# Output projection of the second layer: the bias of the last row tile's last column block moves onto the tensor engine, and its two consumers read PSUM directly

A Trainium2 kernel in raw Bass, reviewed for correctness before it was run.

## The reference

~~~python
import jax, jax.numpy as jnp
from jax import lax
import numpy as np
D_MODEL = 2048
BATCH = 1
SEQ = 256
DEPTH = 2
N_MIXERS = 2
N_HEADS = 16
HEAD_DIM = D_MODEL // N_HEADS
ATTN_WIDTH = N_HEADS * HEAD_DIM
MOBA_BLOCK = 256
MOBA_TOPK = 3
Q_CHUNK = 8
ROPE_THETA = 10000.0
CONV_WIDTH = D_MODEL
CONV_K = 31
RMS_EPS = 1e-6
LN_EPS = 1e-5
NEG = -1e30
N_ATTN_LAYERS = (DEPTH + 1) // 2
N_CONV_LAYERS = DEPTH // 2
kernel_name = "hybrid_moba_conformer_sandwich"
def rms_norm(x, g):
    xf = x.astype(jnp.float32)
    y = xf * lax.rsqrt(jnp.mean(xf * xf, axis=-1, keepdims=True) + RMS_EPS)
    return (y * g.astype(jnp.float32)).astype(x.dtype)
def layer_norm(x, g, b):
    xf = x.astype(jnp.float32)
    mu = jnp.mean(xf, axis=-1, keepdims=True)
    var = jnp.mean(jnp.square(xf - mu), axis=-1, keepdims=True)
    y = (xf - mu) * lax.rsqrt(var + LN_EPS)
    return (y * g.astype(jnp.float32) + b.astype(jnp.float32)).astype(x.dtype)
def apply_rope(t):
    s, d = t.shape[2], t.shape[3]
    half = d // 2
    inv_freq = 1.0 / (ROPE_THETA ** (jnp.arange(half, dtype=jnp.float32) * 2.0 / d))
    ang = jnp.arange(s, dtype=jnp.float32)[:, None] * inv_freq[None, :]
    cos, sin = jnp.cos(ang), jnp.sin(ang)
    tf = t.astype(jnp.float32)
    t1, t2 = tf[..., :half], tf[..., half:]
    return jnp.concatenate([t1 * cos - t2 * sin, t2 * cos + t1 * sin], axis=-1).astype(t.dtype)
def moba_attention(q, k, v):
    b, h, s, d = q.shape
    nb = -(-s // MOBA_BLOCK)
    pad = nb * MOBA_BLOCK - s
    kp = jnp.pad(k, ((0, 0), (0, 0), (0, pad), (0, 0)))
    vp = jnp.pad(v, ((0, 0), (0, 0), (0, pad), (0, 0)))
    k_blk = kp.reshape(b, h, nb, MOBA_BLOCK, d)
    v_blk = vp.reshape(b, h, nb, MOBA_BLOCK, d)
    k_mean = jnp.mean(k_blk.astype(jnp.float32), axis=3)
    scale = d ** -0.5
    q_blk = jnp.arange(s) // MOBA_BLOCK
    gate = jnp.einsum('bhsd,bhnd->bhsn', q.astype(jnp.float32), k_mean)
    past = jnp.arange(nb)[None, :] < q_blk[:, None]
    gate = jnp.where(past, gate, NEG)
    kk = min(MOBA_TOPK, nb)
    _, sel = lax.top_k(gate, kk)
    sel_valid = sel < q_blk[:, None]
    b_idx = jnp.arange(b)[:, None, None, None]
    h_idx = jnp.arange(h)[None, :, None, None]
    n_chunks = s // Q_CHUNK
    def chunk(c):
        start = c * Q_CHUNK
        qc = lax.dynamic_slice_in_dim(q, start, Q_CHUNK, axis=2)
        selc = lax.dynamic_slice_in_dim(sel, start, Q_CHUNK, axis=2)
        validc = lax.dynamic_slice_in_dim(sel_valid, start, Q_CHUNK, axis=2)
        j = start // MOBA_BLOCK
        k_own = lax.dynamic_index_in_dim(k_blk, j, axis=2, keepdims=False)
        v_own = lax.dynamic_index_in_dim(v_blk, j, axis=2, keepdims=False)
        k_sel = k_blk[b_idx, h_idx, selc]
        v_sel = v_blk[b_idx, h_idx, selc]
        s_own = jnp.einsum('bhqd,bhkd->bhqk', qc, k_own).astype(jnp.float32) * scale
        s_sel = jnp.einsum('bhqd,bhqnkd->bhqnk', qc, k_sel).astype(jnp.float32) * scale
        qpos = start + jnp.arange(Q_CHUNK)
        kpos = j * MOBA_BLOCK + jnp.arange(MOBA_BLOCK)
        s_own = jnp.where(kpos[None, :] <= qpos[:, None], s_own, NEG)
        s_sel = jnp.where(validc[..., None], s_sel, NEG)
        scores = jnp.concatenate(
            [s_own, s_sel.reshape(b, h, Q_CHUNK, kk * MOBA_BLOCK)], axis=-1)
        p = jax.nn.softmax(scores, axis=-1).astype(v.dtype)
        p_own = p[..., :MOBA_BLOCK]
        p_sel = p[..., MOBA_BLOCK:].reshape(b, h, Q_CHUNK, kk, MOBA_BLOCK)
        return (jnp.einsum('bhqk,bhkd->bhqd', p_own, v_own)
                + jnp.einsum('bhqnk,bhqnkd->bhqd', p_sel, v_sel))
    outs = lax.map(chunk, jnp.arange(n_chunks))
    return outs.transpose(1, 2, 0, 3, 4).reshape(b, h, s, d)
def moba_mixer(hn, w_in, w_out):
    b, s, _ = hn.shape
    proj = hn @ w_in
    q, k, v, z = jnp.split(proj, 4, axis=-1)
    to_heads = lambda t: t.reshape(b, s, N_HEADS, HEAD_DIM).transpose(0, 2, 1, 3)
    q, k, v = apply_rope(to_heads(q)), apply_rope(to_heads(k)), to_heads(v)
    o = moba_attention(q, k, v).transpose(0, 2, 1, 3).reshape(b, s, ATTN_WIDTH)
    return (o * jax.nn.silu(z)) @ w_out
def conformer_mixer(hn, w_in, b_in, w_dw, b_dw, ln_g, ln_b, w_out, b_out):
    proj = hn @ w_in
    ab = proj[..., :2 * CONV_WIDTH] + b_in
    z = proj[..., 2 * CONV_WIDTH:]
    a, g = jnp.split(ab, 2, axis=-1)
    u = a * jax.nn.sigmoid(g)
    u = lax.conv_general_dilated(
        u, w_dw[:, None, :].astype(u.dtype), window_strides=(1,),
        padding=((CONV_K - 1, 0),), dimension_numbers=('NWC', 'WIO', 'NWC'),
        feature_group_count=CONV_WIDTH) + b_dw
    u = jax.nn.silu(layer_norm(u, ln_g, ln_b))
    return (u * jax.nn.silu(z)) @ w_out + b_out
def setup_inputs(seed: int = 0) -> dict:
    key = jax.random.key(seed)
    ks = jax.random.split(key, 16)
    f32 = jnp.float32
    nrm = lambda k, shape, scale: jax.random.normal(k, shape, f32) * scale
    return {
        "x": nrm(ks[0], (BATCH, SEQ, D_MODEL), 1.0),
        "pre_norm_g": 1.0 + nrm(ks[1], (DEPTH, D_MODEL), 0.05),
        "post_norm_g": 1.0 + nrm(ks[2], (DEPTH, D_MODEL), 0.05),
        "attn_w_in": nrm(ks[3], (N_ATTN_LAYERS, D_MODEL, 4 * ATTN_WIDTH), D_MODEL ** -0.5),
        "attn_w_out": nrm(ks[4], (N_ATTN_LAYERS, ATTN_WIDTH, D_MODEL), ATTN_WIDTH ** -0.5),
        "conv_w_in": nrm(ks[5], (N_CONV_LAYERS, D_MODEL, 3 * CONV_WIDTH), D_MODEL ** -0.5),
        "conv_b_in": nrm(ks[6], (N_CONV_LAYERS, 2 * CONV_WIDTH), 0.02),
        "conv_w_dw": nrm(ks[7], (N_CONV_LAYERS, CONV_K, CONV_WIDTH), CONV_K ** -0.5),
        "conv_b_dw": nrm(ks[8], (N_CONV_LAYERS, CONV_WIDTH), 0.02),
        "conv_ln_g": 1.0 + nrm(ks[9], (N_CONV_LAYERS, CONV_WIDTH), 0.05),
        "conv_ln_b": nrm(ks[10], (N_CONV_LAYERS, CONV_WIDTH), 0.02),
        "conv_w_out": nrm(ks[11], (N_CONV_LAYERS, CONV_WIDTH, D_MODEL), CONV_WIDTH ** -0.5),
        "conv_b_out": nrm(ks[12], (N_CONV_LAYERS, D_MODEL), 0.02),
    }
def reference(x, pre_norm_g, post_norm_g, attn_w_in, attn_w_out, conv_w_in, conv_b_in,
              conv_w_dw, conv_b_dw, conv_ln_g, conv_ln_b, conv_w_out, conv_b_out):
    for i in range(DEPTH):
        hn = rms_norm(x, pre_norm_g[i])
        li = i // N_MIXERS
        if i % N_MIXERS == 0:
            y = moba_mixer(hn, attn_w_in[li], attn_w_out[li])
        else:
            y = conformer_mixer(hn, conv_w_in[li], conv_b_in[li], conv_w_dw[li], conv_b_dw[li],
                                conv_ln_g[li], conv_ln_b[li], conv_w_out[li], conv_b_out[li])
        x = x + rms_norm(y, post_norm_g[i])
    return x
_drawn_inputs = setup_inputs
def setup_inputs(seed=0):
    import zlib
    import numpy as np
    out = dict(_drawn_inputs(seed))
    spreads = {}
    factors = {'conv_b_in': 4.332, 'conv_ln_b': 4.847}
    for name, (base, spread) in spreads.items():
        noise = np.random.default_rng([zlib.crc32(name.encode()), seed]).standard_normal(out[name].shape)
        drawn = base * np.exp(spread * noise) if base else spread * noise
        out[name] = __import__('jax').numpy.asarray(drawn.astype(out[name].dtype))
    for name, factor in factors.items():
        out[name] = (out[name] * factor).astype(out[name].dtype)
    return out
~~~

## The kernel before

This version passed the check below.

Parts that the change does not touch are left out, as marked.

~~~python
import numpy as np
from contextlib import ExitStack
import concourse.bass as bass
from concourse import mybir
P = 128
SEQ = 256
D = 2048
MT = SEQ // P
KT = D // P
NCOL = 512
SL_K = 2
SLICES = KT // SL_K
RING = 4
LOADS = 4
G = 4
NG = D // NCOL
HALF = 64
TAPS = 31
PAD = TAPS - 1
UW = PAD + SEQ
SCALE = float(P) ** -0.5
RMS_EPS = 1e-6
LN_EPS = 1e-5
S_QKVZ = 0
S_OUT0 = S_QKVZ + 4 * NG * SLICES
S_AG = S_OUT0 + NG * SLICES
S_Z = S_AG + 2 * NG * SLICES
S_OUT1 = S_Z + NG * SLICES
V_PRE0, V_PRE1, V_BA, V_BG, V_BDW, V_LNG, V_LNB = range(0, 7 * KT, KT)
NPRE = 2 * KT
NVEC = 5 * KT
ROOT_AT = 27
STAT_AT = 25
ROWS_AT = (7, 9, 11, 23)
LEAD = 2
SPLIT_AFTER = ((), (), (2,), (3,), (4, 5), (6,), (7, 8), (9,))
FINE = 2
SQUARES_AFTER = (1, 2, 3, 5)
STAGED = 4
OUT_PARTS = ([slice(c, c + NCOL) for c in range(0, D, NCOL)],
             [slice(0, 768), slice(768, 1408), slice(1408, 1792), slice(1792, D)])
BLK = 32
BIASED_AT = {(0, 20): 1, (1, 14): 2, (2, 9): 3, (3, 5): 4, (4, 2): 5, (4, 26): 6, (5, 22): 7}
GLU_AT = {(0, 25): 1, (1, 19): 2, (2, 14): 3, (3, 10): 4, (4, 7): 5, (5, 1): 6, (5, 27): 7}
# ... lines 45 to 48 left out
FINAL_AT = (0, 4, 8, 10)
SILU_AT = (1, 6)
# ... lines 51 to 54 left out
TURN_Q, TURN_K = 15, 24
SCORES_AT = 26
TURN_P, VALUES_AT, GATE_ROWS_AT, TURN_U, SPLIT_U = 2, 4, 7, 8, 13
DW_ROWS = TAPS * KT // 4
def build(nc, x, pre_g, post_g, w_in0, w_out0, w_in1, b_in, w_dw, b_dw, ln_g, ln_b, w_out1, b_out,
          rope_cos, rope_sin, identity, causal, out):
    f32, f32r = mybir.dt.float32, mybir.dt.float32r
    ALU, ACT, AX = mybir.AluOpType, mybir.ActivationFunctionType, mybir.AxisListType
    ctx = ExitStack()
    with ctx:
        def sem(name):
            return ctx.enter_context(nc.semaphore(name))
        arena = ctx.enter_context(nc.sbuf_tensor("arena", [P, 207 * 256], f32))
        KB = 1024
# ... lines 69 to 81 left out
        A = 80 * KB
# ... lines 83 to 85 left out
        B = 112 * KB
# ... lines 87 to 90 left out
        z_row1 = at("z_row1", B + 16 * KB, [P, MT, D])
        y1 = at("y1", B, [P, MT, D])
        zT = at("zT", B, [P, KT - G, SEQ])
        gpost1 = at("gpost1", A + 16 * KB, [P, D])
        bout = at("bout", A + 24 * KB, [P, D])
        Dr = 144 * KB
        q_row = at("q_row", Dr, [P, MT, NCOL])
# ... lines 98 to 102 left out
        junk0 = at("junk0", Dr + 12 * KB, [P, NCOL])
        y0 = at("y0", Dr, [P, MT, D])
        ag_row = at("ag_row", Dr, [P, 2, MT, NCOL])
        sig = at("sig", Dr + 8 * KB, [P, 2, 2, SEQ])
        u_pad = at("u_pad", Dr + 12 * KB, [P, KT, UW])
        junk2 = at("junk2", B, [P, NCOL])
        yg1 = at("yg1", A, [P, MT, D])
        vT_hi = at("vT_hi", Dr, [P, KT, SEQ], f32r)
        vT_lo = at("vT_lo", Dr + 16 * KB, [P, KT, SEQ], f32r)
        C = 176 * KB
        v_row = at("v_row", C, [P, MT, NCOL])
        z_row = at("z_row", C + 4 * KB, [P, MT, NCOL])
        u_row = at("u_row", C + 8 * KB, [P, MT, NCOL])
        pT = at("pT", C + 12 * KB, [P, G, 3 * P])
        cT = at("cT", C, [P, KT, SEQ])
        uT = at("uT", C + 27 * KB, [P, G, SEQ])
        junk1 = at("junk1", C + 16 * KB, [P, NCOL])
        vec_rows = at("vec_rows", C, [NVEC, P])
        dw_rows = at("dw_rows", C + 512, [DW_ROWS, 4, P])
        pre_rows = at("pre_rows", C + 2 * KB + 512, [NPRE, P])
        vec = at("vec", C + 20 * KB, [P, NPRE + NVEC])
        taps = at("taps", C + 20 * KB + 512, [P, TAPS * KT])
        cos_t = at("cos_t", C + 22 * KB + 512, [P, MT, P])
        sin_t = at("sin_t", C + 23 * KB + 512, [P, MT, P])
        ident = at("ident", C + 24 * KB + 512, [P, P])
        mask = at("mask", C + 25 * KB, [P, P])
        small = at("small", C + 25 * KB + 512, [P, 128])
        idle = at("idle", C + 26 * KB + 512, [P, P], mybir.dt.bfloat16)
        ssq = small[:, 2:10].rearrange("p (m n) -> p m n", m=MT)
        mean_sq = small[:, 10:12]
        mean_sum = small[:, 0:2]
        mean_part = small[:, 110:112]
        w_first = [(at(f"w_first_hi{i}", off, [P, SL_K, NCOL], f32r), at(f"w_first_lo{i}", off + 4 * KB, [P, SL_K, NCOL], f32r))
                   for i, off in enumerate((C, C + 8 * KB, Dr + 16 * KB, Dr + 24 * KB))]
        rms = [small[:, 12 + 2 * i:14 + 2 * i] for i in range(4)]
        row_max = small[:, 20:28].rearrange("p (h m) -> p h m", h=G)
        neg_max = small[:, 28:36].rearrange("p (h m) -> p h m", h=G)
        row_sum = small[:, 36:44].rearrange("p (h m) -> p h m", h=G)
        inv_sum = small[:, 44:52].rearrange("p (h m) -> p h m", h=G)
        bn = small[:, 52:100].rearrange("p (m n s) -> p m n s", m=MT, n=NG)
        mv = small[:, 100:104].rearrange("p (m s) -> p m s", m=MT)
        rstd = small[:, 104:106]
        var_eps = small[:, 106:108]
        m_half = small[:, 108:110]
        acc = ctx.enter_context(nc.psum_tensor("acc", [P, 2, MT, NCOL], f32))
        X = [ctx.enter_context(nc.psum_tensor(f"X{i}", [P, NCOL], f32)) for i in range(4)]
        raw_ready = [sem(f"raw_ready{i}") for i in range(LOADS)]
        hi_ready = [sem(f"hi_ready{i}") for i in range(RING)]
        lo_ready = [sem(f"lo_ready{i}") for i in range(RING)]
# ... lines 152 to 168 left out
        gpost0_in = sem("gpost0_in")
        bcast1_in = sem("bcast1_in")
        vec_T = sem("vec_T")
        vec_ready = sem("vec_ready")
# ... lines 173 to 199 left out
        tap_ready = sem("tap_ready")
        conv_step = sem("conv_step")
        conv_done = sem("conv_done")
        masked = sem("masked")
        cR_done = sem("cR_done")
        c_ready = sem("c_ready")
        bn_ready = sem("bn_ready")
        mv_ready = sem("mv_ready")
        var_ready = sem("var_ready")
        rstd_ready = sem("rstd_ready")
        stat_ready = sem("stat_ready")
        centred = sem("centred")
        norm_ready = sem("norm_ready")
        zT_done = sem("zT_done")
        z_turned = sem("z_turned")
        silu_ready = sem("silu_ready")
        t_ready = sem("t_ready")
        vhi_ready, vlo_ready = sem("vhi_ready"), sem("vlo_ready")
        y_ready = sem("y_ready")
        yg_ready = sem("yg_ready")
        o_ready = sem("o_ready")
        row0_done = sem("row0_done")
        part_ready = sem("part_ready")
        row1_done = sem("row1_done")
        stored = sem("stored")
        def conv_bank(e):
            return X[1 + e % 2]
        def out0_bank(n, m):
            return X[2 + m][:] if n == 2 else acc[:, n % 2, m]
        block = ctx.enter_context(nc.Block())
        def cols(w):
            return w.rearrange("(t p) n -> p t n", p=P)
        def rounds(first, it, per, s):
            in_loop = first == S_AG and not isinstance(it, int)
            shift = RING if in_loop or first + s >= S_AG + RING else 0
            return it * (per // RING) + (first + s - shift) // RING + 1
        def apart(first, it, s):
            return first == S_AG and isinstance(it, int) and it == 0 and s < RING
        def hi_of(first, it, s):
            return w_first[s][0][:] if apart(first, it, s) else w_hi[:, s % RING]
        def lo_of(first, it, s):
            return w_first[s][1][:] if apart(first, it, s) else w_lo[:, s % RING]
        def units(h, m):
            return SLICES + (RING * m + h + 1 if h < RING else RING + h + 1)
        def x_chunk(h):
            return h if h < 4 else 2 + h // 2
        def of_tile(t, even, pair, count):
            return (even, t // 2 + 1) if t % 2 == 0 else (pair, count)
        def loaded(first, it, per, s):
# ... lines 249 to 253 left out
        def _(sp):
# ... lines 255 to 266 left out
            def x_load(first, last):
                c = slice(first * SEQ, (last + 1) * SEQ)
                sp.dma_start(xrow[:, :, c], xv[:, :, c]).then_inc(x_in[x_chunk(first)], 16)
            def w_load(n, first, last, done):
                k = 2 * SL_K * n
                sp.dma_start(raw[:, n, first:last + 1], wv[:, k + first:k + last + 1, 0:NCOL]).then_inc(done, 16)
            sp.dma_start(ident[:], identity).then_inc(ident_in, 16)
            x_load(0, 0)
            w_load(0, 0, 0, tile_in[0])
# ... lines 276 to 301 left out
            for j in range(16):
                n, part = OUT0_ORDER[2 * j]
                load(S_OUT0, 0, 32, j, w_out0[0], n * NCOL, part // 2)
                if j == 3:
                    sp.wait_ge(w_used[RING - 1], rounds(S_OUT0, 0, 0, -1))
                    sp.dma_start(gpost0[:], post_g[0:1].to_broadcast([P, D])).then_inc(gpost0_in, 16)
            def pair_load(i, j):
                    u = S_AG // 2 + j
# ... lines 310 to 323 left out
            for j in range(8):
                pair_load(0, j)
                if j == 6:
                    sp.wait_ge(w_used[RING - 1], rounds(S_OUT0, 0, 0, 4 * SLICES - 1))
                    sp.dma_start(brow[:], b_in[0:1].to_broadcast([P, 2 * D])).then_inc(bias_in, 16)
            with sp.Fori(1, NG) as i:
                for j in range(8):
# ... lines 331 to 334 left out
            for j in range(16):
                n, part = OUT1_ORDER[2 * j]
                load(S_OUT1, 0, 32, j, w_out1[0], n * NCOL, part // 2)
                if j == 5:
                    sp.wait_ge(w_used[RING - 1], rounds(S_OUT1, 0, 0, -1))
                    sp.dma_start(gpost1[:], post_g[1:2].to_broadcast([P, D])).then_inc(bcast1_in, 16)
                    sp.dma_start(bout[:], b_out[0:1].to_broadcast([P, D])).then_inc(bcast1_in, 16)
            ov = out.rearrange("b (m p) n -> p (b m) n", p=P)
            n = 0
# ... lines 344 to 350 left out
        def _(pe):
            def row_products(first, s, m, hi, lo):
                par = ((first + s) // SLICES) % 2
                a, rows = acc[:, par, m], slice(m * P, (m + 1) * P)
# ... lines 355 to 360 left out
                return last
            def slice_products(first, it, per, s, hi, lo, place=None, banks=None):
                slot = s % RING
                block_no, part = place or (s // SLICES, s % SLICES)
# ... lines 365 to 388 left out
            def acc_free(b):
# ... lines 390 to 394 left out
                if o >= 32:
                    pe.wait_ge(y_ready, MT * (o - 31))
            def input_T(layer, h):
                if layer == 0:
# ... lines 399 to 467 left out
            pe.wait_ge(pre_in, 16)
            nc.tensor.transpose(X[3][:, 0:NPRE], pre_rows[:], ident[0:NPRE, 0:NPRE]).then_inc(vec_T, 1)
            keep_clock(3)
            input_T(0, 0)
# ... lines 472 to 529 left out
            for s in last_slices:
                pe.wait_ge(lo_ready[s % RING], rounds(S_OUT0, 0, 0, s))
                last = row_products(S_OUT0, s, 0, uT_hi, uT_lo)
            last.then_inc(row0_done, 1)
            for s in last_slices:
                if s == last_slices[-1]:
# ... lines 536 to 572 left out
            def two_blocks(i, first):
                for s in range(SLICES if first else 0, 2 * SLICES):
# ... lines 575 to 579 left out
                    slice_products(S_AG, i, 16, s, xT_hi, xT_lo)
                    if s == 3 and not first:
                        conv_input_pair(2 * i - 1, 1, False)
                    if s == (9 if first else 11):
                        conv_input_pair(2 * i, 0, first)
            two_blocks(0, True)
            with pe.Fori(1, NG) as i:
                two_blocks(i, False)
            def conv_rows(j):
                pe.wait_ge(conv_done, G * (j + 1))
# ... lines 590 to 593 left out
                for m in range(MT):
                    for c in range(G):
                        last = nc.tensor.transpose(X[3 - 3 * m][:, c * P:(c + 1) * P],
                                                   cT[:, G * j + c, m * P:(m + 1) * P], ident[:])
                    last.then_inc(cR_done, 1)
            def statistics_wide():
                pe.wait_ge(rstd_ready, 1)
                for i, stat in enumerate((mv[:, :, 0], rstd)):
                    for m in range(MT):
                        last = nc.tensor.matmul(X[1][:, i * SEQ + m * P:i * SEQ + (m + 1) * P],
                                                stat[:, m:m + 1].to_broadcast([P, P]), ident[:],
                                                start=True, stop=True)
                last.then_inc(stat_ready, 1)
# ... lines 607 to 611 left out
            for s in range(4 * SLICES):
# ... lines 613 to 615 left out
                if s == 3:
                    conv_input_pair(2 * NG - 1, 1, False)
                if s in ROWS_AT:
                    conv_rows(ROWS_AT.index(s))
                if s == STAT_AT:
                    statistics_wide()
            for s in range(4 * SLICES):
                n, part = OUT1_ORDER[s]
                if part == 0:
                    acc_free(32 + n)
                if n == 0 and part % 2 == 0:
                    pe.wait_ge(vlo_ready, part // 2 + 1)
                if s < 4 * SLICES - RING:
                    slice_products(S_OUT1, 0, 0, s, vT_hi, vT_lo, (n, part))
                if s == 1:
                    last_gate_T()
            def last_products(m):
                for s in range(4 * SLICES - RING, 4 * SLICES):
                    slot = s % RING
                    pe.wait_ge(lo_ready[slot], rounds(S_OUT1, 0, 0, s))
                    for i in range(SL_K):
                        k = SL_K * (s % SLICES) + i
                        rows = slice(m * P, (m + 1) * P)
                        a = acc[:, 1, m]
                        nc.tensor.matmul(a, vT_hi[:, k, rows], w_hi[:, slot, i], start=False, stop=False)
                        nc.tensor.matmul(a, vT_hi[:, k, rows], w_lo[:, slot, i], start=False, stop=False)
                        last = nc.tensor.matmul(a, vT_lo[:, k, rows], w_hi[:, slot, i], start=False,
                                                stop=(k == KT - 1))
                return last
            last_products(0).then_inc(row0_done, 1)
            last_products(1).then_inc(row1_done, 1)
        @block.scalar
        def _(act):
            def high(first, it, per, s):
                u = first // 2 + s // 2
                slot = s % RING
                if isinstance(it, int) and first + it == 0 and s == 2:
                    act.wait_ge(half_in, 16)
                else:
                    act.wait_ge(raw_ready[u % LOADS], loaded(first, it, per, s))
                half = s % 2
                if apart(first, it, s):
                    nc.scalar.activation(w_first[s][0][:], raw[:, u % LOADS, 2 * half:2 * half + 2], ACT.Copy
                                         ).then_inc(first_hi[s], 1)
                    return
                if first or not isinstance(it, int) or it or s >= RING:
                    act.wait_ge(w_used[slot], rounds(first, it, per, s) - 1)
                nc.scalar.activation(w_hi[:, slot], raw[:, u % LOADS, 2 * half:2 * half + 2], ACT.Copy
                                     ).then_inc(hi_ready[slot], 1)
            def block_rows(first, it, per, s, dst, scale, func=ACT.Copy):
                act.wait_ge(w_used[RING - 1], rounds(first, it, per, s))
                par = ((first + s) // SLICES) % 2
                for m in range(MT):
                    last = nc.scalar.activation(dst[:, m], acc[:, par, m], func, scale=scale[:, m:m + 1])
                last.then_inc(rows_out, 1)
            def row_high(h, m):
# ... lines 672 to 674 left out
                for c in range(2):
                    t = 2 * h + c
                    last = nc.scalar.activation(
                        xT_hi[:, t, m * P:(m + 1) * P], X[h % 4][:, c * SEQ + m * P:c * SEQ + (m + 1) * P], ACT.Copy,
                        scale=vec[:, V_PRE1 + t:V_PRE1 + t + 1])
                last.then_inc(xhi_ready, 1)
            def input_high(layer, n, vcol):
                act.wait_ge(xT_done, units(n, 1) if layer else n + 1)
                for c in range(2):
                    t = 2 * n + c
                    last = nc.scalar.activation(
                        xT_hi[:, t], X[n % 4][:, c * SEQ:(c + 1) * SEQ], ACT.Copy,
                        scale=vec[:, vcol + t:vcol + t + 1])
                last.then_inc(xhi_ready, 1)
            def squares(junk, row, m, n, before):
                if before:
                    act.wait_ge(ssq_ready, before)
                nc.scalar.activation(junk, row, ACT.Square, accum_out=ssq[:, m, n:n + 1]).then_inc(ssq_ready, 1)
            act.dma_start(pre_rows[:], pre_g.rearrange("l (t c) -> (l t) c", c=P)).then_inc(pre_in, 16)
            act.wait_ge(vec_T, 1)
            nc.scalar.activation(vec[:, 0:NPRE], X[3][:, 0:NPRE], ACT.Copy).then_inc(vec_ready, 1)
            act.wait_ge(vec_ready, 1)
            def input_squares(junk, n, m, before):
                squares(junk, xrow[:, m, n * NCOL:(n + 1) * NCOL], m, n, before)
            def wait_columns(n):
                for i in sorted({x_chunk(2 * n), x_chunk(2 * n + 1)}):
                    act.wait_ge(x_in[i], 16)
            def tile_high(t):
                h, c = t // 2, t % 2
                if t:
                    ready, n = of_tile(t, tile_T, xT_done, h + 1)
                    act.wait_ge(ready, n)
                    nc.scalar.activation(xT_hi[:, t], X[t][:, 0:SEQ], ACT.Copy,
                                         scale=vec[:, V_PRE0 + t:V_PRE0 + t + 1]
                                         ).then_inc(xhi_ready if c else tile_xhi, 1)
                if t == 2 * FINE - 1:
                    act.wait_ge(raw_ready[0], 16)
                else:
                    act.wait_ge(tile_in[t], 16)
                nc.scalar.activation(w_hi[:, h, c], raw[:, 0, t], ACT.Copy
                                     ).then_inc(hi_ready[h] if c else tile_whi, 1)
            for h in range(SLICES):
# ... lines 717 to 751 left out
            def group(g, first):
                for s in range(SLICES + LEAD if first else 0, 4 * SLICES):
# ... lines 754 to 756 left out
                    if s == 12 and first:
                        act.wait_ge(vec_T, 2)
                        nc.scalar.activation(vec[:, NPRE:NPRE + NVEC], X[1][:, 0:NVEC], ACT.Copy)
                        nc.scalar.activation(taps[:], X[0][:, 0:TAPS * KT], ACT.Copy).then_inc(vec_ready, 1)
                    if s == 11:
                        if first:
# ... lines 763 to 777 left out
            def out0_squares(n):
                for m in range(MT):
                    if n == NG - 1 and m == 0:
                        act.wait_ge(row0_done, 1)
                    else:
                        act.wait_ge(w_used[OUT0_LAST[n] % RING], rounds(S_OUT0, 0, 0, OUT0_LAST[n]))
# ... lines 784 to 831 left out
            def first_taps(e):
# ... lines 833 to 835 left out
                for c in range(2):
                    last = nc.scalar.activation(u_pad[:, 2 * e + c, PAD:UW], X[0][:, c * SEQ:(c + 1) * SEQ], ACT.Copy)
                last.then_inc(upad_ready, 1)
                act.wait_ge(upad_ready, e + 1)
# ... lines 840 to 857 left out
                                                bias=vec[:, V_LNB + t:V_LNB + t + 1])
                last.then_inc(silu_ready, 1)
            def final_high(n):
                act.wait_ge(t_ready, n + 1)
                nc.scalar.activation(vT_hi[:, 4 * n:4 * n + 4], cT[:, 4 * n:4 * n + 4], ACT.Copy).then_inc(vhi_ready, 1)
            for s in range(4 * SLICES):
                high(S_Z, 0, 0, s)
                if s == 4:
                    sigmoids(2 * NG - 1)
                if s == 7:
                    first_taps(2 * NG - 1)
                if s % SLICES == 3 and s > SLICES:
                    n = s // SLICES - 1
                    block_rows(S_Z, 0, 0, 8 * n + 7, z_row1[:, :, n * NCOL:(n + 1) * NCOL], rms[2], ACT.Silu)
                for j in range(NG - 1):
                    for m in range(MT):
                        if s == ROWS_AT[j] + 3:
                            act.wait_ge(cR_done, MT * j + m + 1)
                            nc.scalar.activation(c_row[:, m, j * NCOL:(j + 1) * NCOL], X[3 - 3 * m][:], ACT.Copy
                                                 ).then_inc(c_ready, 1)
                if s in (30, 31):
                    affine_silu(s - 30)
            def out1_squares(n):
                for m in range(MT):
                    act.wait_ge(y_ready, MT * n + m + 1)
                    squares(junk1[:], y1[:, m, n * NCOL:(n + 1) * NCOL], m, n, 24 + MT * n + m)
            for s in range(4 * SLICES):
                high(S_OUT1, 0, 0, s)
                if s == 3:
                    block_rows(S_Z, 0, 0, 31, z_row1[:, :, 3 * NCOL:4 * NCOL], rms[2], ACT.Silu)
                if s in FINAL_AT:
                    final_high(FINAL_AT.index(s))
                if s in SILU_AT:
                    affine_silu(2 + SILU_AT.index(s))
                if s in (18, 20, 28):
                    out1_squares((18, 20, 28).index(s))
            out1_squares(NG - 1)
        @block.vector
        def _(dve):
            def low(first, it, per, s):
                u = first // 2 + s // 2
                slot = s % RING
                half = s % 2
                if apart(first, it, s):
                    dve.wait_ge(first_hi[s], 1)
                else:
                    dve.wait_ge(hi_ready[slot], rounds(first, it, per, s))
                nc.vector.tensor_tensor(lo_of(first, it, s), raw[:, u % LOADS, 2 * half:2 * half + 2],
                                        hi_of(first, it, s).bitcast(f32), ALU.subtract
                                        ).then_inc(first_lo[s] if apart(first, it, s) else lo_ready[slot], 1)
            def row_low(h, m):
                dve.wait_ge(xhi_ready, units(h, m))
                for c in range(2):
                    t, rows = 2 * h + c, slice(m * P, (m + 1) * P)
                    last = nc.vector.scalar_tensor_tensor(
                        out=xT_lo[:, t, rows], in0=X[h % 4][:, c * SEQ + m * P:c * SEQ + (m + 1) * P],
                        scalar=vec[:, V_PRE1 + t:V_PRE1 + t + 1], in1=xT_hi[:, t, rows].bitcast(f32),
                        op0=ALU.mult, op1=ALU.subtract)
                last.then_inc(xlo_ready, 1)
            def input_low(layer, n, vcol):
                dve.wait_ge(xhi_ready, units(n, 1) if layer else n + 1)
                for c in range(2):
                    t = 2 * n + c
                    last = nc.vector.scalar_tensor_tensor(
                        out=xT_lo[:, t], in0=X[n % 4][:, c * SEQ:(c + 1) * SEQ],
                        scalar=vec[:, vcol + t:vcol + t + 1], in1=xT_hi[:, t].bitcast(f32),
                        op0=ALU.mult, op1=ALU.subtract)
                last.then_inc(xlo_ready, 1)
            def mean_square(first):
                nc.vector.tensor_scalar(mean_sq, first, 1.0 / D, RMS_EPS, ALU.mult, ALU.add).then_inc(ms_ready, 1)
            def mean_of_parts(ready, count):
                dve.wait_ge(ssq_ready, ready)
# ... lines 930 to 932 left out
            def tile_low(t):
                h, c = t // 2, t % 2
                if t == 0:
                    dve.wait_ge(vec_ready, 1)
                    dve.wait_ge(tile_T, 1)
                    nc.vector.tensor_scalar(xT_hi[:, 0], X[0][:, 0:SEQ], vec[:, V_PRE0:V_PRE0 + 1], None, ALU.mult
                                            ).then_inc(tile_xhi, 1)
                ready, n = of_tile(t, tile_xhi, xhi_ready, h + 1)
                dve.wait_ge(ready, n)
                nc.vector.scalar_tensor_tensor(
                    out=xT_lo[:, t], in0=X[t][:, 0:SEQ], scalar=vec[:, V_PRE0 + t:V_PRE0 + t + 1],
                    in1=xT_hi[:, t].bitcast(f32), op0=ALU.mult, op1=ALU.subtract
                    ).then_inc(xlo_ready if c else tile_xlo, 1)
                ready, n = of_tile(t, tile_whi, hi_ready[h], 1)
                dve.wait_ge(ready, n)
                nc.vector.tensor_tensor(w_lo[:, h, c], raw[:, 0, t], w_hi[:, h, c].bitcast(f32), ALU.subtract
                                        ).then_inc(lo_ready[h] if c else tile_wlo, 1)
            for h in range(SLICES):
# ... lines 951 to 1015 left out
            def maxima(g, h):
                dve.wait_ge(s_done, G * g + h + 1)
                diagonal = X[h][:].rearrange("p (i t k) -> p i t k", i=2, t=2)[:, :, 0]
                nc.vector.tensor_tensor(diagonal, diagonal, mask[:].rearrange("p (i k) -> p i k", i=1)
                                        .to_broadcast([P, 2, P]), ALU.add).then_inc(masked, 1)
                dve.wait_ge(masked, G * g + h + 1)
                nc.vector.reduce_max(row_max[:, h, 0:1], X[h][:, 0:P], AX.X)
# ... lines 1023 to 1070 left out
            def mean_with_last(ready, part):
                dve.wait_ge(ssq_ready, ready)
                dve.wait_ge(part_ready, part)
                nc.vector.scalar_tensor_tensor(out=mean_sq, in0=ssq[:, :, NG - 1], scalar=1.0 / D, in1=mean_part,
                                               op0=ALU.mult, op1=ALU.add).then_inc(ms_ready, 1)
            mean_but_last(14, 2)
            def residual(c, r, y, done):
# ... lines 1078 to 1088 left out
            def row_residual(m, hs):
                for h in hs:
                    c = slice(h * SEQ, (h + 1) * SEQ)
                    nc.vector.scalar_tensor_tensor(
                        out=xrow[:, m, c], in0=y0[:, m, c], scalar=rms[1][:, m:m + 1], in1=xrow[:, m, c],
                        op0=ALU.mult, op1=ALU.add).then_inc(x1_ready[m], 1)
            row_mean(0)
            out0_rows(NG - 1, (0,))
# ... lines 1097 to 1137 left out
            def glu(e):
                dve.wait_ge(sig_ready, e + 1)
                a = ag_row[:, e % 2, :, 0:SEQ]
                nc.vector.tensor_tensor(a, a, sig[:, e % 2], ALU.mult).then_inc(glu_ready, 1)
            def conv_tap(h, c, k):
                part = conv_bank(h)[:, c * SEQ:(c + 1) * SEQ]
# ... lines 1144 to 1185 left out
            dve.wait_ge(mv_ready, MT)
            nc.vector.tensor_scalar(var_eps, mv[:, :, 1], LN_EPS, None, ALU.add).then_inc(var_ready, 1)
            def normalise(n):
                wide = [X[1][:, i * SEQ:(i + 1) * SEQ].rearrange("p (o r) -> p o r", o=1).to_broadcast([P, 4, SEQ])
                        for i in range(2)]
                c = cT[:, 4 * n:4 * n + 4]
                dve.wait_ge(stat_ready, 1)
                nc.vector.tensor_tensor(c, c, wide[0], ALU.subtract).then_inc(centred, 1)
                dve.wait_ge(centred, n + 1)
                nc.vector.tensor_tensor(c, c, wide[1], ALU.mult).then_inc(norm_ready, 1)
            def gate(n):
                dve.wait_ge(silu_ready, n + 1)
                if n < NG - 1:
                    dve.wait_ge(z_turned, 4 * (n + 1))
                    c = cT[:, 4 * n:4 * n + 4]
                    last = nc.vector.tensor_tensor(c, c, zT[:, 4 * n:4 * n + 4], ALU.mult)
                else:
                    dve.wait_ge(zT_done, 1)
                    for b in range(2):
                        c = cT[:, 4 * n + 2 * b:4 * n + 2 * b + 2]
                        last = nc.vector.tensor_tensor(c, c, X[2 + b][:].rearrange("p (t r) -> p t r", t=2), ALU.mult)
                last.then_inc(t_ready, 1)
            def final_low(n):
                dve.wait_ge(vhi_ready, n + 1)
                nc.vector.tensor_tensor(vT_lo[:, 4 * n:4 * n + 4], cT[:, 4 * n:4 * n + 4],
                                        vT_hi[:, 4 * n:4 * n + 4].bitcast(f32), ALU.subtract).then_inc(vlo_ready, 1)
            turn_gate(0, (2, 3))
            turn_gate(1, (0,))
            normalise(0)
            normalise(1)
            turn_gate(1, (1,))
            gate(0)
            normalise(2)
            final_low(0)
            turn_gate(1, (2, 3))
            gate(1)
            normalise(3)
            final_low(1)
            turn_gate(2, range(4))
            gate(2)
            gate(3)
            final_low(2)
            final_low(3)
            def out1_biased(n, m):
                if n == NG - 1:
                    if m == 0:
                        dve.wait_ge(row0_done, 2)
                    else:
                        dve.wait_ge(row1_done, 1)
                else:
                    dve.wait_ge(w_used[OUT1_LAST[n] % RING], rounds(S_OUT1, 0, 0, OUT1_LAST[n]))
                if n == 0:
                    dve.wait_ge(bcast1_in, 32)
                c = slice(n * NCOL, (n + 1) * NCOL)
                nc.vector.tensor_tensor(y1[:, m, c], acc[:, n % 2, m], bout[:, c], ALU.add).then_inc(y_ready, 1)
            def out1_gained(n, m):
                dve.wait_ge(y_ready, MT * n + m + 1)
                c = slice(n * NCOL, (n + 1) * NCOL)
                nc.vector.tensor_tensor(yg1[:, m, c], y1[:, m, c], gpost1[:, c], ALU.mult).then_inc(yg_ready, 1)
            for s in range(OUT1_POOL, 4 * SLICES):
                low(S_OUT1, 0, 0, s)
                if s in (17, 19, 27):
                    n = (17, 19, 27).index(s)
                    for m in range(MT):
                        out1_biased(n, m)
                    for m in range(MT):
                        out1_gained(n, m)
            mean_but_last(30, 4)
            out1_biased(NG - 1, 0)
            out1_gained(NG - 1, 0)
            def last_residual(m, c):
                nc.vector.scalar_tensor_tensor(
                    out=xrow[:, m, c], in0=yg1[:, m, c], scalar=rms[3][:, m:m + 1], in1=xrow[:, m, c],
                    op0=ALU.mult, op1=ALU.add).then_inc(o_ready, 1)
            def last_mean(ready, m):
                dve.wait_ge(ssq_ready, ready)
                dve.wait_ge(part_ready, 2)
                nc.vector.scalar_tensor_tensor(out=mean_sq[:, m:m + 1], in0=ssq[:, m, NG - 1:NG], scalar=1.0 / D,
                                               in1=mean_part[:, m:m + 1], op0=ALU.mult, op1=ALU.add
                                               ).then_inc(ms_ready, 1)
            last_mean(31, 0)
            dve.wait_ge(rms_ready, 5)
            dve.wait_ge(yg_ready, MT * (NG - 1) + 1)
            for c in OUT_PARTS[0]:
                last_residual(0, c)
            out1_biased(NG - 1, 1)
            out1_gained(NG - 1, 1)
            last_mean(32, 1)
            dve.wait_ge(rms_ready, 6)
            dve.wait_ge(yg_ready, MT * NG)
            for c in OUT_PARTS[1]:
                last_residual(1, c)
        @block.gpsimd
        def _(pool):
            nc.gpsimd.memset(idle[:], 0.0).then_inc(const_set, 1)
            nc.gpsimd.memset(m_half, -0.5).then_inc(const_set, 1)
            pool.wait_ge(const_set, 2)
            def inverse_root(out_, in_, power, ready, count, done):
                pool.wait_ge(ready, count)
                nc.gpsimd.tensor_tensor(out_, in_, power, ALU.pow).then_inc(done, 1)
            inverse_root(rms[0], mean_sq, m_half, ms_ready, 1, rms_ready)
            pool.wait_ge(rope_in, 48)
            def rotate(row, block_no, steps):
                pool.wait_ge(rows_out, block_no)
                for m in range(MT):
                    v = row[:, m].rearrange("p (h d) -> p h d", h=G)
                    t = rope_t[:, m].rearrange("p (h d) -> p h d", h=G)
                    for a in range(2):
                        o = slice(a * HALF, (a + 1) * HALF)
                        w = slice((1 - a) * HALF, (2 - a) * HALF)
                        last = nc.gpsimd.tensor_tensor(
                            t[:, :, o], v[:, :, w], sin_t[:, m:m + 1, o].to_broadcast([P, G, HALF]), ALU.mult)
                last.then_inc(rope_step, 1)
                pool.wait_ge(rope_step, steps + 1)
                for m in range(MT):
                    v = row[:, m].rearrange("p (h d) -> p h d", h=G)
                    last = nc.gpsimd.tensor_tensor(v, v, cos_t[:, m:m + 1, :].to_broadcast([P, G, P]), ALU.mult)
                last.then_inc(rope_step, 1)
                pool.wait_ge(rope_step, steps + 2)
                last = nc.gpsimd.tensor_tensor(row[:], row[:], rope_t[:], ALU.add)
                last.then_inc(rope_step, 1)
            with pool.Fori(0, NG) as g:
# ... lines 1308 to 1310 left out
            def low(first, it, per, s):
# ... lines 1312 to 1315 left out
                nc.gpsimd.tensor_tensor(w_lo[:, slot], raw[:, u % LOADS, 2 * half:2 * half + 2],
                                        w_hi[:, slot].bitcast(f32), ALU.subtract).then_inc(lo_ready[slot], 1)
            for m in range(MT):
                inverse_root(rms[1][:, m:m + 1], mean_sq[:, m:m + 1], m_half[:, m:m + 1], ms_ready, 2 + m, rms_ready)
# ... lines 1320 to 1335 left out
_ROPE_THETA = 10000.0
def kernel(x, pre_norm_g, post_norm_g, attn_w_in, attn_w_out, conv_w_in, conv_b_in, conv_w_dw, conv_b_dw,
# ... lines 1338 to 1352 left out
    for name, value in ins.items():
        a = np.ascontiguousarray(value)
        arrays[f"in_{name}"] = a
        args[name] = nc.dram_tensor(f"in_{name}", a.shape, mybir.dt.from_np(a.dtype), kind="ExternalInput").ap()
    args["out"] = nc.dram_tensor("out", (1, SEQ, D), mybir.dt.float32, kind="ExternalOutput").ap()
# ... lines 1358 to 1361 left out
~~~

## The change

The change shortens the kernel's tail. For the last 512 columns of the second row tile, `b_out` is added by one extra matmul inside the open accumulation group, so the vector engine no longer needs a separate bias pass before the squares and the gain multiply. The bias row is split into a rounded high part on partitions 0–31 and a remainder on 32–63. A selector with ones on partitions 0 and 32 sums the two parts into every output row. ScalarE's squares and VectorE's gain multiply then take the finished block straight from `acc[:, 1, 1]`.

~~~diff
--- before.py
+++ after.py
@@ -123,8 +123,10 @@
         vec = at("vec", C + 20 * KB, [P, NPRE + NVEC])
         taps = at("taps", C + 20 * KB + 512, [P, TAPS * KT])
         cos_t = at("cos_t", C + 22 * KB + 512, [P, MT, P])
         sin_t = at("sin_t", C + 23 * KB + 512, [P, MT, P])
+        bias_parts = at("bias_parts", C + 22 * KB + 512, [P, NCOL], f32r)
+        pick = at("pick", C + 25 * KB, [P, P], f32r)
         ident = at("ident", C + 24 * KB + 512, [P, P])
         mask = at("mask", C + 25 * KB, [P, P])
         small = at("small", C + 25 * KB + 512, [P, 128])
         idle = at("idle", C + 26 * KB + 512, [P, P], mybir.dt.bfloat16)
@@ -220,8 +222,9 @@
         o_ready = sem("o_ready")
         row0_done = sem("row0_done")
         part_ready = sem("part_ready")
         row1_done = sem("row1_done")
+        bias_hi_set, bias_set = sem("bias_hi_set"), sem("bias_set")
         stored = sem("stored")
         def conv_bank(e):
             return X[1 + e % 2]
         def out0_bank(n, m):
@@ -642,8 +645,10 @@
                         last = nc.tensor.matmul(a, vT_lo[:, k, rows], w_hi[:, slot, i], start=False,
                                                 stop=(k == KT - 1))
                 return last
             last_products(0).then_inc(row0_done, 1)
+            pe.wait_ge(bias_set, 2)
+            nc.tensor.matmul(acc[:, 1, 1], pick[0:2 * BLK], bias_parts[0:2 * BLK], start=False, stop=False)
             last_products(1).then_inc(row1_done, 1)
         @block.scalar
         def _(act):
             def high(first, it, per, s):
@@ -878,10 +883,15 @@
                 if s in (30, 31):
                     affine_silu(s - 30)
             def out1_squares(n):
                 for m in range(MT):
-                    act.wait_ge(y_ready, MT * n + m + 1)
-                    squares(junk1[:], y1[:, m, n * NCOL:(n + 1) * NCOL], m, n, 24 + MT * n + m)
+                    if n == NG - 1 and m == 1:
+                        act.wait_ge(row1_done, 1)
+                        y = acc[:, 1, 1]
+                    else:
+                        act.wait_ge(y_ready, MT * n + m + 1)
+                        y = y1[:, m, n * NCOL:(n + 1) * NCOL]
+                    squares(junk1[:], y, m, n, 24 + MT * n + m)
             for s in range(4 * SLICES):
                 high(S_OUT1, 0, 0, s)
                 if s == 3:
                     block_rows(S_Z, 0, 0, 31, z_row1[:, :, 3 * NCOL:4 * NCOL], rms[2], ACT.Silu)
@@ -890,8 +900,12 @@
                 if s in SILU_AT:
                     affine_silu(2 + SILU_AT.index(s))
                 if s in (18, 20, 28):
                     out1_squares((18, 20, 28).index(s))
+                if s == 18:
+                    act.wait_ge(bcast1_in, 32)
+                    nc.scalar.activation(bias_parts[0:2 * BLK], bout[0:2 * BLK, (NG - 1) * NCOL:NG * NCOL], ACT.Copy
+                                         ).then_inc(bias_hi_set, 1)
             out1_squares(NG - 1)
         @block.vector
         def _(dve):
             def low(first, it, per, s):
@@ -1227,30 +1241,41 @@
             final_low(2)
             final_low(3)
             def out1_biased(n, m):
                 if n == NG - 1:
-                    if m == 0:
-                        dve.wait_ge(row0_done, 2)
-                    else:
-                        dve.wait_ge(row1_done, 1)
+                    dve.wait_ge(row0_done, 2)
                 else:
                     dve.wait_ge(w_used[OUT1_LAST[n] % RING], rounds(S_OUT1, 0, 0, OUT1_LAST[n]))
                 if n == 0:
                     dve.wait_ge(bcast1_in, 32)
                 c = slice(n * NCOL, (n + 1) * NCOL)
                 nc.vector.tensor_tensor(y1[:, m, c], acc[:, n % 2, m], bout[:, c], ALU.add).then_inc(y_ready, 1)
             def out1_gained(n, m):
-                dve.wait_ge(y_ready, MT * n + m + 1)
                 c = slice(n * NCOL, (n + 1) * NCOL)
-                nc.vector.tensor_tensor(yg1[:, m, c], y1[:, m, c], gpost1[:, c], ALU.mult).then_inc(yg_ready, 1)
+                if n == NG - 1 and m == 1:
+                    dve.wait_ge(row1_done, 1)
+                    y = acc[:, 1, 1]
+                else:
+                    dve.wait_ge(y_ready, MT * n + m + 1)
+                    y = y1[:, m, c]
+                nc.vector.tensor_tensor(yg1[:, m, c], y, gpost1[:, c], ALU.mult).then_inc(yg_ready, 1)
+            def bias_product_parts():
+                dve.wait_ge(bias_hi_set, 1)
+                lo = slice(BLK, 2 * BLK)
+                nc.vector.tensor_tensor(bias_parts[lo], bout[lo, (NG - 1) * NCOL:NG * NCOL],
+                                        bias_parts[lo].bitcast(f32), ALU.subtract).then_inc(bias_set, 1)
+                one = [ident[0:2 * BLK, b:b + 1].to_broadcast([2 * BLK, P]) for b in (0, BLK)]
+                nc.vector.tensor_tensor(pick[0:2 * BLK], one[0], one[1], ALU.add).then_inc(bias_set, 1)
             for s in range(OUT1_POOL, 4 * SLICES):
                 low(S_OUT1, 0, 0, s)
                 if s in (17, 19, 27):
                     n = (17, 19, 27).index(s)
                     for m in range(MT):
                         out1_biased(n, m)
                     for m in range(MT):
                         out1_gained(n, m)
+                    if n == 1:
+                        bias_product_parts()
             mean_but_last(30, 4)
             out1_biased(NG - 1, 0)
             out1_gained(NG - 1, 0)
             def last_residual(m, c):
@@ -1267,9 +1292,8 @@
             dve.wait_ge(rms_ready, 5)
             dve.wait_ge(yg_ready, MT * (NG - 1) + 1)
             for c in OUT_PARTS[0]:
                 last_residual(0, c)
-            out1_biased(NG - 1, 1)
             out1_gained(NG - 1, 1)
             last_mean(32, 1)
             dve.wait_ge(rms_ready, 6)
             dve.wait_ge(yg_ready, MT * NG)
~~~

## The check

The check is the build for the chip, then a run in the instruction-level simulator with its race detector on. The run must end, and the outputs must be finite and agree with the reference within bounds. The ways it can end:

A. it passes
B. a data race: two accesses to the same memory (SBUF, PSUM or DRAM) that nothing orders, a PSUM bank conflict among them
C. a semaphore race: a wait that different increments can meet, or an increment or clear that is not ordered with a wait and can change what the wait sees
D. deadlock or hang: instructions wait on each other for ever, whether the build finds the cycle, the simulator stops, or the run times out
E. NaN or inf turns up in an output or on the way
F. wrong values: finite, but they differ from the reference by more than the check allows
G. a read of memory that was never written or still holds another tile's data, or an access out of bounds
H. the build refuses the kernel: no space, an operand or instruction that the hardware rules do not allow, or a check of the builder such as low-precision accumulation
I. the chip stops the program with an error

## The review, before the run

**New buffers.** `bias_parts` starts at C+22.5 KB and is 2 KB, so it exactly covers `cos_t` and `sin_t` and ends where `ident` starts. `pick` covers the 512 bytes of `mask` and ends at `small`. The old contents are dead. GpSimd's last cos/sin reads come before the final `rope_step` increments of layer 0, whose results feed attention and everything later. VectorE itself read `mask`, in the add that increments `masked`, VectorE then waited for `masked`, and VectorE writes `pick` later. Safe.

**Values.** ScalarE rounds `bout` into rows 0–63. VectorE then replaces rows 32–63 with `bout - hi`, in place and element by element. `pick` is `ident[:, 0] + ident[:, 32]`, broadcast, so it is 1 on partitions 0 and 32 and 0 elsewhere. The product is hi + lo in all 128 rows. All 64 contracted partitions of both operands are written. Safe.

**Dtypes and partitions.** Both matmul operands are written as f32r by a compute engine, like `w_hi` and `w_lo`. VectorE's SBUF inputs start together, at partition 32 or at 0. The output is 512 fp32 columns, one bank. Safe.

**Accumulation.** The extra matmul uses `start=False, stop=False`. It falls between earlier parts of block 3 and `last_products(1)`, which closes the group. The bank's previous tenant, block 1, is drained through the `y_ready` wait in `acc_free`. Safe.

**Semaphores.**
- `bias_hi_set` gets 1 and is waited at 1.
- `bias_set` gets 2, both from VectorE, and is waited at 2.
- `y_ready` now ends at 7. Visible waits need at most 7, because both consumers of the eighth value moved to `row1_done`.
- `yg_ready` still reaches 8 and `ssq_ready` still reaches 32.

**Deadlock.** ScalarE's bias copy at s = 18 needs `y_ready` 2, which VectorE gives at s = 17, and `bcast1_in` 32. VectorE waits for that copy at s = 19. TensorE waits for `bias_set` only after `last_products(0)`. There is no cycle.

**Least trusted: the two readers of `acc[:, 1, 1]`.** Before the change only VectorE read this block's result from the bank, in `out1_biased`, and ScalarE squared the SBUF copy `y1`. Now ScalarE does `act.wait_ge(row1_done, 1)` and squares `acc[:, 1, 1]`. VectorE does `dve.wait_ge(row1_done, 1)` in `out1_gained` and multiplies the same bank by `gpost1`. The same increment releases both.

Nothing orders one read after the other. VectorE waits for `ssq_ready` 32 only in `last_mean(32, 1)`, which follows the gain multiply. ScalarE waits for nothing from VectorE past block 3, row 0.

The overlap is likely in time too. Row 1 needs 4·2·3 = 24 matmuls of 512 columns, about 5 µs. In that time VectorE must finish one bias pass, one gain pass, the mean, the wait for the root and four residual pieces, roughly 4.5 µs. ScalarE is idle by then. Both engines would start on the bank within a few hundred nanoseconds, and each read lasts over half a microsecond.

The Trainium skill's page "PSUM — Partial Sum Buffer" counts ScalarE and VectorE reads of one bank and quadrant at once as a collision, reads against reads included. It reports wrong data and an error status. These reads cover all four quadrants of the bank.

The visible layer 0 code is consistent with respecting this. `row_mean(0)` precedes `out0_rows(NG - 1, (0,))`, which would put VectorE's bank read after ScalarE's squares.

The doubt is whether the race detector reports two reads or only pairs with a write. The omitted `out0` lines could contain a concurrent pair that already passed. A fix would make VectorE wait for `ssq_ready` 32 before the gain multiply, for example by moving `last_mean(32, 1)` ahead of it.

Chances: A 0.38, B 0.54, C 0.01, D 0.01, E 0.01, F 0.02, G 0.01, H 0.02, I 0.00.

Forecast: B.

## The result

The version failed with a data race.

~~~text
PsumBankConflict: PSUM bank conflict (core 0): Activation READ(acc) and the earlier DVE READ(acc) both use PSUM bank 3, partitions 0-31, and nothing orders them: the earlier instruction is DVE instruction #1230 and engine Activation is only synchronized with DVE instructions through #1223. Two engines may not access one 2048-byte PSUM bank within the same 32-partition quadrant at the same time, reads included and whether or not their bytes overlap (here partitions 0-127 on DVE and 0-127 on Activation): the bank is one single-ported RAM per partition and the hardware does not arbitrate. On trn2 the NEFF runs to completion and NRT reports TRAINIUM_NC_ERROR_TYPE_PSUM_COLLISION (NRT_EXEC_COMPLETED_WITH_ERR, code 1004), a colliding read can return corrupted data and a colliding Activation or DVE write is mostly dropped; measured for every pairing of a PE write, an Activation read or write and a DVE read or write in one block, clean across quadrants and across banks. Order the two with a semaphore wait, or put them on different banks. (neuron-cc's scheduler fences such pairs, in a pass concourse does not run; Tile serializes the accesses to each PSUM bank.)
Prior Instruction I-6442 : DVE TensorTensor wait:S[row1_done]>=1 out=[dt.float32@yg1_77_set+3584:[[4096, 128], [1, 512]]] in=[dt.float32@acc_set+1536:[[2048, 128], [1, 512]], dt.float32@gpost1_63_set+1536:[[2048, 128], [1, 512]]] op=AluOpType.mult  update:S[yg_ready]++1
Current Instruction I-4611 : ACT Activation wait:S[ssq_ready]>=31 out=[dt.float32@junk1_86_set:[[512, 128], [1, 512]], dt.float32@small_98_set+9:[[128, 128], [1, 1]]] in=[dt.float32@acc_set+1536:[[2048, 128], [1, 512]], 0, 1, 0] func=ActivationFunctionType.Square  update:S[ssq_ready]++1
~~~

## The repair

A later version passed the same check. Against the failing version:

~~~diff
--- before.py
+++ after.py
@@ -1246,19 +1246,19 @@
                 else:
                     dve.wait_ge(w_used[OUT1_LAST[n] % RING], rounds(S_OUT1, 0, 0, OUT1_LAST[n]))
                 if n == 0:
                     dve.wait_ge(bcast1_in, 32)
                 c = slice(n * NCOL, (n + 1) * NCOL)
                 nc.vector.tensor_tensor(y1[:, m, c], acc[:, n % 2, m], bout[:, c], ALU.add).then_inc(y_ready, 1)
             def out1_gained(n, m):
                 c = slice(n * NCOL, (n + 1) * NCOL)
                 if n == NG - 1 and m == 1:
-                    dve.wait_ge(row1_done, 1)
+                    dve.wait_ge(ssq_ready, 32)
                     y = acc[:, 1, 1]
                 else:
                     dve.wait_ge(y_ready, MT * n + m + 1)
                     y = y1[:, m, c]
                 nc.vector.tensor_tensor(yg1[:, m, c], y, gpost1[:, c], ALU.mult).then_inc(yg_ready, 1)
             def bias_product_parts():
                 dve.wait_ge(bias_hi_set, 1)
                 lo = slice(BLK, 2 * BLK)
                 nc.vector.tensor_tensor(bias_parts[lo], bout[lo, (NG - 1) * NCOL:NG * NCOL],
@@ -1287,20 +1287,20 @@
                 dve.wait_ge(part_ready, 2)
                 nc.vector.scalar_tensor_tensor(out=mean_sq[:, m:m + 1], in0=ssq[:, m, NG - 1:NG], scalar=1.0 / D,
                                                in1=mean_part[:, m:m + 1], op0=ALU.mult, op1=ALU.add
                                                ).then_inc(ms_ready, 1)
             last_mean(31, 0)
             dve.wait_ge(rms_ready, 5)
             dve.wait_ge(yg_ready, MT * (NG - 1) + 1)
             for c in OUT_PARTS[0]:
                 last_residual(0, c)
+            last_mean(32, 1)
             out1_gained(NG - 1, 1)
-            last_mean(32, 1)
             dve.wait_ge(rms_ready, 6)
             dve.wait_ge(yg_ready, MT * NG)
             for c in OUT_PARTS[1]:
                 last_residual(1, c)
         @block.gpsimd
         def _(pool):
             nc.gpsimd.memset(idle[:], 0.0).then_inc(const_set, 1)
             nc.gpsimd.memset(m_half, -0.5).then_inc(const_set, 1)
             pool.wait_ge(const_set, 2)
~~~

## Which parts matter

Each of these was run through the same check:

- only the part of the repair at lines 1255 to 1255 (from `dve.wait_ge(row1_done, 1)`) of the failing version: passed the check
- only the part of the repair at lines 1296 to 1297 (from `out1_gained(NG - 1, 1)`) of the failing version: passed the check

## Why

**The lines.** Two engines read PSUM block `acc[:, 1, 1]` at the end of the kernel, and both are released by the same increment.

- ScalarE, in `out1_squares`, runs `act.wait_ge(row1_done, 1)` and squares `y = acc[:, 1, 1]`.
- VectorE, in `out1_gained(NG - 1, 1)`, runs `dve.wait_ge(row1_done, 1)` and multiplies the same `y` by `gpost1`.

`acc` is `[P, 2, MT, NCOL]` in fp32, so `acc[:, 1, 1]` starts at element (1·2 + 1)·512 = 1536. That is the `acc_set+1536` in both instructions of the report, and the bank is the 3 it names. Both accesses cover partitions 0–127. The report names the quadrant 0–31, but all four are shared.

**Why nothing orders them.** The flagged activation also waits for `ssq_ready` ≥ 31. That number is `24 + MT * n + m` = 24 + 2·3 + 1. ScalarE produces it with its own preceding square, so it says nothing about VectorE.

ScalarE's last wait on VectorE before this is `y_ready` ≥ 7, given by `out1_biased(NG - 1, 0)`. Counting VectorE's compute instructions from there:

- the gain multiply of row 0 is the 1st;
- `last_mean(31, 0)` is the 2nd;
- the four `last_residual(0, c)` are the 3rd to 6th;
- the gain multiply of row 1 is the 7th.

From #1223 that reaches #1230, the two numbers in the message. This takes the numbering to skip waits, which the match supports.

In the other direction, VectorE waits for `ssq_ready` 32 only in `last_mean(32, 1)`, which the failing version places after the gain multiply. Each read is ordered after the closing matmul, and neither is ordered after the other. The version before had no such pair: VectorE alone read the bank in `out1_biased(NG - 1, 1)`, and ScalarE squared the SBUF copy `y1` after `y_ready` 8.

**The repair.** Both of its edits put VectorE's read behind ScalarE's, and each passed the check alone.

- Line 1255 replaces `dve.wait_ge(row1_done, 1)` by `dve.wait_ge(ssq_ready, 32)`. The 32nd increment is the completion of ScalarE's square of this bank. That square itself waited for `row1_done`, so the new wait also covers the matmuls.
- Lines 1296 to 1297 move `last_mean(32, 1)` ahead of `out1_gained(NG - 1, 1)`. The mean waits for `ssq_ready` 32, and the gain multiply follows it in VectorE's program order. The `row1_done` wait left in `out1_gained` is then redundant.

Either edit is a cure, because it adds a true dependency and does not hide one. Neither can deadlock, because ScalarE's last square waits for nothing that VectorE does after `y_ready` 7. Together they are more than correctness needs. The swap also lets the mean go out before the gain multiply, so GpSimd's root can start earlier. No timing is shown for that.

The other lines of the change, meaning the bias matmul, `bias_parts`, `pick` and their semaphores, are untouched by the repair. They stand in a version that passed.

**Not settled.** The report shows missing order. It does not show how far the two reads overlapped in simulated time, or whether any value would have been wrong. The opposite order, with ScalarE waiting for `yg_ready` 8 before its square, should also separate the reads; not run.

## On a chip

Yes, if the two reads overlap in time, which the shared release by `row1_done` allows: the Trainium skill's page "PSUM — Partial Sum Buffer" says a ScalarE read against a VectorE read of one bank and quadrant raises `PSUM_COLLISION` (status 1004) and mostly returns wrong data to the colliding readers. This rests on that page and on the tool message, which names the same error and says that a colliding read can return corrupted data; no chip run of this kernel is shown.

## The review in hindsight

The review was right. The deciding step was to list the readers of `acc[:, 1, 1]` before and after the change, and then to look for an edge between the two new ones: "The same increment releases both." and "Nothing orders one read after the other."

It also stated that "ScalarE waits for nothing from VectorE past block 3, row 0". The message confirms this, since #1223 counts out to `out1_biased(NG - 1, 0)`. The fix it offered as an example, moving `last_mean(32, 1)` ahead of the gain multiply, is one of the two repair parts that pass alone.

One weakness is real but small. It left 0.38 on a pass because it doubted that the detector would report two reads. The timing estimate of the overlap was not needed for the verdict, since the message objects to missing order; no run shown confirms or refutes that estimate.

## What to carry to other kernels

When a change makes a consumer read PSUM directly where it used to read an SBUF copy, list every engine that now touches that bank and find a wait between each pair, reads against reads included. Two consumers released by one producer's semaphore are each ordered after the producer and not, by that semaphore, after each other. A semaphore that one consumer's read already raises when it completes can serve as the edge, if the waited value cannot be reached without that read: either as an explicit wait before the other read, or by placing an instruction that already waits for it ahead of that read on the same engine.
